# A change to a kernel

A Trainium2 kernel in Tile. Each change is traced through the code before it is run; then its result is given, and at the end why.

## The inputs

From the reference program:

~~~python
D_MODEL = 1024
BATCH = 1
SEQ = 512
DEPTH = 1
CHUNK = 64
MIX_WIDTH = D_MODEL
POOL_WIDTH = D_MODEL // 2
POOL_GROUPS = 4
POOL_GROUP_DIM = POOL_WIDTH // POOL_GROUPS
POOL_WINDOWS = (2, 4, 8, 16)
GDN_WIDTH = MIX_WIDTH - POOL_WIDTH
GDN_HEADS = 4
GDN_HEAD_DIM = GDN_WIDTH // GDN_HEADS
CONV_WIDTH = 4
D_FF = 4 * D_MODEL
EPS = 1e-6
IN_WIDTH = POOL_WIDTH + 4 * GDN_WIDTH + 2 * GDN_HEADS
DEPTH_2 = 2
N_MIXERS = 2
NEG_INF = -1e30
FORCE_SCORE = 1e9
N_HEADS = 16
HEAD_DIM = 64
N_KV_GROUPS = 4
HEADS_PER_GROUP = N_HEADS // N_KV_GROUPS
ATTN_WIDTH = N_HEADS * HEAD_DIM
KV_WIDTH = N_KV_GROUPS * HEAD_DIM
CMP_BLOCK = 32
CMP_STRIDE = 16
CMP_HIDDEN = 256
SEL_BLOCK = 64
SEL_TOPK = 16
WINDOW = 512
Q_BLOCK = 64
NSA_IN = ATTN_WIDTH + 6 * KV_WIDTH + 3 * N_HEADS + ATTN_WIDTH
SSM_WIDTH = D_MODEL
SSM_GROUP = 16
SSM_GROUPS = SSM_WIDTH // SSM_GROUP
SSM_STATE = 64
SCAN_CHUNK = 128
DT_MIN = 1e-3
DT_MAX = 1e-1
_drawn_inputs = setup_inputs
def setup_inputs(seed=0):
    out = dict(first_inputs(seed))
    for name, value in second_inputs(seed + 1).items():
        if name != "x":
            out[name + "_2"] = value
    return out
def setup_inputs(seed=0):
    import zlib
    import numpy as np
    out = dict(_drawn_inputs(seed))
    spreads = {}
    factors = {'norm_mix': 3.092,
     'gdn_norm': 7.112,
     'norm_mlp': 3.416,
     'l0_norm_2': 7.109,
     'l0_cmp_k_pe_2': 8.0,
     'l0_cmp_v_pe_2': 34.094,
     'l1_norm_2': 27.38,
     'l1_log_dt_2': 83.176,
     'l1_lambda_re_2': 200.0,
     'l1_lambda_im_2': 70.744,
     'l1_b_re_2': 139.92,
     'l1_b_im_2': 133.24,
     'l1_c_re_2': 130.688,
     'l1_c_im_2': 111.784,
     'final_norm_2': 23.804}
    for name, (base, spread) in spreads.items():
        noise = np.random.default_rng([zlib.crc32(name.encode()), seed]).standard_normal(out[name].shape)
        drawn = base * np.exp(spread * noise) if base else spread * noise
        out[name] = __import__('jax').numpy.asarray(drawn.astype(out[name].dtype))
    for name, factor in factors.items():
        out[name] = (out[name] * factor).astype(out[name].dtype)
    return out
~~~

## The kernel

This version passes the check below. Parts that the changes do not touch are left out, as marked.

~~~python
import math
from contextlib import ExitStack
import numpy as np
import concourse.bass as bass
import concourse.tile as tile
from concourse import mybir
F32 = mybir.dt.float32
F32R = mybir.dt.float32r
AF = mybir.ActivationFunctionType
ALU = mybir.AluOpType
AX = mybir.AxisListType
PSUM = bass.MemoryType.PSUM
EPS = 1e-6
class Kit:
    def __init__(self, tc, ctx):
        self.tc, self.nc, self.ctx = tc, tc.nc, ctx
        self.consts = ctx.enter_context(tc.tile_pool(name="consts", bufs=1))
        self.wraw = ctx.enter_context(tc.tile_pool(name="wraw", bufs=2))
        self.whl = ctx.enter_context(tc.tile_pool(name="whl", bufs=2))
        self.state = ctx.enter_context(tc.tile_pool(name="state", bufs=1))
        self.work = ctx.enter_context(tc.tile_pool(name="work", bufs=2))
        self.psd = ctx.enter_context(tc.tile_pool(name="psd", bufs=3, space=PSUM))
        nc = self.nc
        self.ones = self.consts.tile([128, 128], F32, name="ones")
        nc.vector.memset(self.ones, 1.0)
        self.eps = self.consts.tile([128, 1], F32, name="eps")
        nc.vector.memset(self.eps, EPS)
        self.hbuf = self.state.tile([128, 8, 512], F32, name="hbuf")
        self.xhbuf = self.state.tile([128, 8, 512], F32R, name="xhbuf")
        self.xlbuf = self.state.tile([128, 8, 512], F32R, name="xlbuf")
# ... lines 31 to 33 left out
    def weights(self, src, width):
        nc = self.nc
        raw = self.wraw.tile([128, width], F32, tag="raw", name="raw")
        nc.sync.dma_start(raw, src)
        hi = self.whl.tile([128, width], F32R, tag="hi", name="hi")
        lo = self.whl.tile([128, width], F32R, tag="lo", name="lo")
        nc.scalar.copy(hi, raw)
        nc.vector.tensor_tensor(lo, raw, hi.bitcast(F32), ALU.subtract)
        return hi, lo
    def mm3(self, ps, w, x, first, last, ksl=None):
        mm = self.nc.tensor.matmul
        mm(ps, w[0], x[0], start=first, stop=False)
        mm(ps, w[0], x[1], start=False, stop=False)
        mm(ps, w[1], x[0], start=False, stop=last)
    def dense(self, src, xs, tag="ps"):
        kt = len(xs)
        hi, lo = self.weights(src, kt * 128)
        ps = self.psd.tile([128, 512], F32, tag="ps", name="ps")
        for k in range(kt):
            s = slice(k * 128, (k + 1) * 128)
            self.mm3(ps, (hi[:, s], lo[:, s]), xs[k], k == 0, k == kt - 1)
        return ps
    def split(self, hi, lo, src, scale=None):
        nc = self.nc
        if scale is None:
            nc.scalar.copy(hi, src)
            nc.vector.tensor_tensor(lo, src, hi.bitcast(F32), ALU.subtract)
        else:
            nc.scalar.activation(hi, src, AF.Copy, scale=scale)
            nc.vector.scalar_tensor_tensor(lo, src, scale, hi.bitcast(F32), ALU.mult, ALU.subtract)
    def sumsq(self, tiles, permute=False):
        nc = self.nc
        acc = self.work.tile([128, 512], F32, tag="acc", name="acc", bufs=1)
        for k, t in enumerate(tiles):
# ... lines 68 to 70 left out
            sq = self.work.tile([128, 512], F32, tag="sq", name="sq")
            nc.scalar.activation(sq, t, AF.Square)
            nc.vector.tensor_tensor(acc, acc, sq, ALU.add)
        ps = self.psd.tile([128, 512], F32, tag="ps", name="ps")
# ... lines 75 to 79 left out
    def rstd_of(self, out, ps, scale, bias):
        nc = self.nc
        v = self.work.tile([128, 512], F32, tag="sq", name="v")
        nc.vector.tensor_scalar(v, ps, scale, bias, ALU.mult, ALU.add)
        y = self.work.tile([128, 512], F32, tag="sq", name="y")
        nc.scalar.activation(y, v, AF.Ln)
        nc.scalar.activation(y, y, AF.Exp, scale=-0.5)
        s = self.work.tile([128, 512], F32, tag="acc", name="s", bufs=1)
        nc.scalar.activation(s, y, AF.Square)
        nc.vector.scalar_tensor_tensor(s, v, -0.5, s, ALU.mult, ALU.mult)
        nc.vector.scalar_tensor_tensor(out, s, 1.5, y, ALU.add, ALU.mult)
    def norm(self, wcol, permute=False):
        for k in range(8):
            src, hi, lo = self.h[k], self.xhi[k], self.xlo[k]
            if permute:
                src = src.rearrange("p (n j) -> p j n", j=8)
                hi, lo = (t.rearrange("p (j n) -> p j n", j=8) for t in (hi, lo))
            self.split(hi, lo, src, wcol[:, k:k + 1])
        ps = self.sumsq(self.h, permute)
        rstd = self.work.tile([128, 512], F32, tag="rstd", name="rstd")
        self.rstd_of(rstd, ps, 1.0 / 1024, EPS)
        return rstd
    def norm2(self, w1, w2):
        nc = self.nc
        w12 = self.work.tile([128, 8], F32, name="w12", bufs=1)
        nc.vector.tensor_tensor(w12, w1, w2, ALU.mult)
        for k in range(8):
            self.split(self.xhi[k], self.xlo[k], self.h[k], w12[:, k:k + 1])
        ps = self.sumsq(self.h)
        r1 = self.work.tile([128, 512], F32, tag="rstd", name="r1")
        self.rstd_of(r1, ps, 1.0 / 1024, EPS)
        for k in range(8):
            nc.vector.scalar_tensor_tensor(self.h[k], self.h[k], w1[:, k:k + 1], r1, ALU.mult, ALU.mult)
        ps = self.sumsq(self.h)
        r2 = self.work.tile([128, 512], F32, tag="rstd", name="r2")
        self.rstd_of(r2, ps, 1.0 / 1024, EPS)
        nc.vector.tensor_tensor(r2, r2, r1, ALU.mult)
        return r2
def mlp(K, wup, wdown, wcol):
    nc = K.nc
    rstd = K.norm(wcol)
    xs = list(zip(K.xhi, K.xlo))
    with K.tc.tile_pool(name="hid", bufs=2) as hp, K.tc.tile_pool(name="mt", bufs=2) as tp:
        for q in range(4):
            hs = []
            for m in range(8):
                ps = K.dense(wup[q * 8 + m], xs)
                t = tp.tile([128, 512], F32, name="t")
                nc.vector.tensor_tensor(t, ps, rstd, ALU.mult)
                r = tp.tile([128, 512], F32, name="r")
                nc.vector.scalar_tensor_tensor(r, t, 0.0, t, ALU.max, ALU.mult)
                hi = hp.tile([128, 512], F32R, tag=f"hh{m}", name=f"hh{m}")
                lo = hp.tile([128, 512], F32R, tag=f"hl{m}", name=f"hl{m}")
                K.split(hi, lo, r)
                hs.append((hi, lo))
            for m in range(8):
                ps = K.dense(wdown[q, m], hs)
                nc.vector.tensor_tensor(K.h[m], K.h[m], ps, ALU.add)
C_ID, C_TRI, C_SAME, C_CH, C_FOLD, C_MA, C_MM, C_LEV, C_CNT, C_END = 0, 128, 256, 384, 640, 704, 768, 832, 1216, 1280
# ... lines 139 to 158 left out
def gdn_head(K, h, rstd, W, V, cst, xs, G, gw, bank, mixh, mixl):
    nc = K.nc
    mm = nc.tensor.matmul
    ident = cst[:, C_ID:C_ID + 128]
# ... lines 163 to 165 left out
    def col(t):
        return t.rearrange("p (i h) -> p i h", i=4)[:, :, h]
    def bc(t, n):
        return t[:, :, None].to_broadcast([128, 4, n])
    def each(f):
        for i in range(4):
            for x in range(2):
                f(i, halves[x], (x * 64, x * 64))
# ... lines 174 to 176 left out
    kq = gw.tile([128, 2, 512], F32, tag="kq", name="kq")
    vT = gw.tile([128, 512], F32, tag="vT", name="vT")
    cw = V["conv"]
    for which, dst in ((1, kq[:, 0, :]), (0, kq[:, 1, :]), (2, vT)):
        t = which * 4 + h
        ps = K.dense(W["win"][4 + t], xs)
        xp = gw.tile([128, 528], F32, tag="cv", name="xp", bufs=3)
        nc.gpsimd.memset(xp[:, 0:4], 0.0)
        nc.vector.tensor_tensor(xp[:, 4:516], ps, rstd, ALU.mult)
        acc = gw.tile([128, 512], F32, tag="cacc", name="cacc")
# ... lines 187 to 191 left out
    z = gw.tile([128, 512], F32, tag="z", name="z")
# ... lines 193 to 197 left out
    kt = gw.tile([128, 4, 128], F32, tag="kt", name="kt", bufs=1)
# ... lines 199 to 202 left out
    ksq = gw.tile([128, 4, 128], F32, tag="s2", name="ksq", bufs=2)
    nc.gpsimd.tensor_tensor(ksq, kt, kt, ALU.mult)
    k2 = gw.tile([128, 4], F32, tag="k2", name="k2")
    nc.vector.tensor_reduce(k2, ksq, AX.X, ALU.add)
    nc.vector.tensor_scalar(k2, k2, EPS, None, ALU.add)
    rk2 = gw.tile([128, 4], F32, tag="rk2", name="rk2")
    nc.vector.reciprocal(rk2, k2)
    rk = gw.tile([128, 4], F32, tag="rk", name="rk")
    nc.scalar.activation(rk, k2, AF.Ln)
    nc.scalar.activation(rk, rk, AF.Exp, scale=-0.5)
    nw = gw.tile([128, 4], F32, tag="nw", name="nw")
# ... lines 214 to 216 left out
    brk2 = gw.tile([128, 4], F32, tag="brk2", name="brk2")
    nc.vector.tensor_tensor(brk2, rk2, beta, ALU.mult)
    brke = gw.tile([128, 4], F32, tag="brke", name="brke")
    nc.vector.tensor_tensor(brke, brk2, eg, ALU.mult)
    brk = gw.tile([128, 4], F32, tag="brk", name="brk")
    nc.vector.tensor_tensor(brk, rk, beta, ALU.mult)
    R = gw.tile([128, 4, 256], F32, tag="R", name="R", bufs=1)
    nc.vector.tensor_tensor(R[:, :, 0:128], pv.rearrange("p (i d) -> p i d", i=4), bc(brk, 128), ALU.mult)
    nc.gpsimd.tensor_tensor(R[:, :, 128:256], kt, bc(brke, 128), ALU.mult)
    kd = gw.tile([128, 4, 128], F32, tag="kd", name="kd")
# ... lines 227 to 233 left out
    gm = gw.tile([128, 4, 128], F32, tag="s2", name="gm", bufs=2)
# ... lines 235 to 238 left out
    dif = gw.tile([128, 4, 64], F32, tag="dif", name="dif", bufs=1)
    nc.vector.tensor_tensor(dif, pd[:, 0:256].rearrange("p (i c) -> p i c", i=4), bc(gcum, 64), ALU.subtract)
    dec = gw.tile([128, 2, 4, 64], F32, tag="dec", name="dec", bufs=1)
# ... lines 242 to 246 left out
    at = gw.tile([128, 4, 64], F32, tag="at", name="at")
    nc.vector.tensor_tensor(at, pq4[:, :, 1, :], dec[:, 0], ALU.mult)
    nc.vector.tensor_tensor(dec[:, 1], dec[:, 1], bc(brk2, 64), ALU.mult)
    M = gw.tile([128, 4, 64], F32, tag="M", name="M")
    nc.vector.tensor_tensor(M, pq4[:, :, 0, :], dec[:, 1], ALU.mult)
    X, U = None, None
    foldb = fold[:, None, :].to_broadcast([128, 4, 64])
    def v4(t):
        return t.rearrange("p (i c) -> p i c", i=4)
    for n in range(6):
        lev = cst[:, None, C_LEV + 64 * n:C_LEV + 64 * n + 64].to_broadcast([128, 4, 64])
        Ms = gw.tile([128, 4, 64], F32, tag="Ms", name="Ms", bufs=3)
        nc.gpsimd.tensor_tensor(Ms, M, lev, ALU.mult)
        U2 = gw.tile([128, 4, 64], F32, tag="U", name="U", bufs=3)
        X2 = gw.tile([128, 4, 64], F32, tag="X", name="X", bufs=3) if n < 5 else None
# ... lines 262 to 266 left out
        else:
            B = gw.tile([128, 4, 64], F32, tag="B", name="B", bufs=2)
# ... lines 269 to 276 left out
        X, U = X2, U2
    sol = gw.tile([128, 4, 256], F32, tag="sol", name="sol")
# ... lines 279 to 286 left out
    AT = gw.tile([128, 2, 4, 128], F32, tag="AT", name="AT", bufs=1)
# ... lines 288 to 294 left out
    gb = gw.tile([128, 4, 128], F32, tag="s2", name="gb", bufs=2)
# ... lines 296 to 299 left out
    qc = gw.tile([128, 4, 2, 64], F32, tag="qc", name="qc")
# ... lines 301 to 310 left out
    S = None
    for n in range(8):
        i, x = n // 2, n % 2
        s = halves[x]
        if n < 7:
# ... lines 316 to 319 left out
            S2 = gw.tile([128, 128], F32, tag="S", name="S", bufs=3)
# ... lines 321 to 325 left out
        S = S2
    oT = gw.tile([128, 4, 2, 64], F32, tag="oT", name="oT", bufs=1)
# ... lines 328 to 330 left out
    sq = gw.tile([128, 512], F32, tag="gsq", name="gsq", bufs=1)
    nc.scalar.activation(sq, oTf, AF.Square, scale=128.0 ** -0.5)
    qq = gw.tile([128, 512], F32, tag="gqq", name="gqq", bufs=1)
# ... lines 334 to 336 left out
    mm(pn, K.ones, sq, start=True, stop=True)
# ... lines 338 to 341 left out
def block1(K, rstd, W, V, cst, mixh, mixl):
# ... lines 343 to 345 left out
    with tc.tile_pool(name="gq", bufs=1) as gq, tc.tile_pool(name="gw", bufs=2) as gw, \
            tc.tile_pool(name="gps", bufs=4, space=PSUM) as gps:
        def bank(name):
            return gps.tile([128, 512], F32, tag="gb", name=name)
        ahi, alo = K.weights(W["ab"], 64)
        wab = gq.tile([128, 8, 16], F32R, name="wab")
# ... lines 352 to 361 left out
        rcol = gq.tile([128, 4], F32, name="rcol")
# ... lines 363 to 366 left out
        ab0 = gq.tile([128, 4, 16], F32, name="ab0")
        nc.vector.tensor_tensor(ab0, pab[:, 0:64].rearrange("p (i c) -> p i c", i=4),
                                rcol[:, :, None].to_broadcast([128, 4, 16]), ALU.mult)
        ab = gq.tile([128, 4, 8], F32, name="ab")
        nc.vector.tensor_tensor(ab, ab0[:, :, 0:8], ab0[:, :, 8:16], ALU.add)
        beta = gq.tile([128, 4, 4], F32, name="beta")
        nc.scalar.activation(beta, ab[:, :, 4:8], AF.Sigmoid)
        y = gq.tile([128, 4, 4], F32, name="y")
        nc.vector.tensor_tensor(y, ab[:, :, 0:4], V["dtb"][:, None, :].to_broadcast([128, 4, 4]), ALU.add)
        ea = gq.tile([128, 4, 4], F32, name="ea")
        nc.scalar.activation(ea, y, AF.Abs)
        nc.scalar.activation(ea, ea, AF.Exp, scale=-1.0)
        dd = gq.tile([128, 4, 4], F32, name="dd")
        nc.vector.tensor_scalar(dd, ea, 2.0, None, ALU.add)
        nc.vector.reciprocal(dd, dd)
        sr = gq.tile([128, 4, 4], F32, name="sr")
        nc.vector.tensor_tensor(sr, ea, dd, ALU.mult)
        s2 = gq.tile([128, 4, 4], F32, name="s2")
        nc.vector.tensor_tensor(s2, sr, sr, ALU.mult)
        pl = gq.tile([128, 4, 4], F32, name="pl")
# ... lines 387 to 392 left out
        eal = gq.tile([128, 4], F32, name="eal")
        nc.scalar.activation(eal, V["alog"], AF.Exp)
        g = gq.tile([128, 16], F32, name="g")
        nc.vector.scalar_tensor_tensor(g.rearrange("p (i h) -> p i h", i=4), y, -1.0,
                                       eal[:, None, :].to_broadcast([128, 4, 4]), ALU.mult, ALU.mult)
        pg = bank("pg")
        mm(pg[:, 0:16], cst[:, C_TRI:C_TRI + 128], g, start=True, stop=True)
        mm(pg[:, 16:32], cst[:, C_SAME:C_SAME + 128], g, start=True, stop=True)
        for x in range(2):
            mm(pg[:, 32 + 16 * x:48 + 16 * x], cst[:, C_CH + 128 * x:C_CH + 128 * x + 128], g, start=True, stop=True)
        gc = gq.tile([128, 64], F32, name="gc")
        nc.vector.tensor_copy(gc, pg[:, 0:64])
        gcum = gc[:, 0:16]
        egl = gq.tile([128, 2, 4, 4], F32, name="egl")
        nc.scalar.activation(egl.rearrange("p a b c -> p (a b c)"), gc[:, 32:64], AF.Exp)
        eg = gq.tile([128, 16], F32, name="eg")
        nc.scalar.activation(eg, gcum, AF.Exp)
        ekd = gq.tile([128, 16], F32, name="ekd")
        nc.vector.tensor_tensor(ekd, gc[:, 16:32], gcum, ALU.subtract)
        nc.scalar.activation(ekd, ekd, AF.Exp)
        for h in range(4):
            gdn_head(K, h, rstd, W, V, cst, xs, {"gcum": gcum, "egl": egl, "eg": eg, "ekd": ekd, "beta": beta}, gw, bank, mixh[4 + h], mixl[4 + h])
        wp = gq.tile([128, 4, 128], F32, name="wp")
        nc.gpsimd.dma_start(wp, W["pool"])
        for gi, w in enumerate((2, 4, 8, 16)):
            ps = K.dense(W["win"][gi], xs)
            a = gw.tile([128, 528], F32, tag="cv", name="pa", bufs=3)
            b = gw.tile([128, 528], F32, tag="cv", name="pb2", bufs=3)
            c = gw.tile([128, 528], F32, tag="cv", name="pc2", bufs=3)
# ... lines 422 to 431 left out
            p = gw.tile([128, 512], F32, tag="cacc", name="pp")
            nc.vector.scalar_tensor_tensor(p, src[:, 16:528], 1.0 / w, a[:, 16:528], ALU.mult, ALU.subtract)
            nc.vector.tensor_tensor(p[:, 0:16], src[:, 16:32], cst[:, C_CNT + 16 * gi:C_CNT + 16 * gi + 16], ALU.mult)
            nc.vector.tensor_tensor(p[:, 0:16], p[:, 0:16], a[:, 16:32], ALU.subtract)
            pm = bank("pm")
# ... lines 437 to 439 left out
NEG = -float(2.0 ** 100)
def r12(v):
    m, e = np.frexp(np.asarray(v, np.float32))
    return np.ldexp(np.rint(m * 4096) / 4096, e).astype(np.float32)
def nsa_consts():
    p = np.arange(128)
    mq = np.zeros((128, 512), np.float32)
    mq[:, 384:] = np.where(p[None, :] <= p[:, None], 0.0, NEG)
    cau = np.where(p[:, None] <= p[None, :], 0.0, NEG).astype(np.float32)
    n = np.arange(32)
    t = np.arange(512)
    ok = (16 * n[None, :] + 31 <= t[:, None]) & (n[None, :] < 31)
    cm = np.where(ok, 0.0, NEG).astype(np.float32)
    nc1 = np.concatenate([mq, cau, cm.reshape(4, 128, 32).transpose(1, 0, 2).reshape(128, 128), np.eye(128, dtype=np.float32)], 1)
    ak = np.zeros((2, 8, 512), np.float32)
    ak[:, 0:2] = t
    ak[0, 4:6] = 1.0
    ak[1, 6:8] = 1.0
    akc = np.zeros((8, 4, 32), np.float32)
    akc[0:2] = 16.0 * n + 15.5
    akc[2:4] = 1.0
    slopes = np.exp2(-8.0 * np.arange(1, 17, dtype=np.float32) / 16).astype(np.float32).reshape(2, 2, 4)
    hi = r12(slopes)
    aq = np.stack([hi, slopes - hi]).reshape(2, 4, 4, 1)
    aq = np.broadcast_to(aq, (2, 4, 4, 128)).reshape(2, 4, 512)
    return {"nc1": nc1, "ak": ak, "akc": akc.reshape(8, 128), "aq": aq, "am": np.ascontiguousarray(cm.T)}
def nsa(K, rstd, W, cst):
    nc, tc = K.nc, K.tc
    mm = nc.tensor.matmul
    def move(o, i):
        nc.scalar.dma_start(o.bitcast(F32), i.bitcast(F32))
    xs = list(zip(K.xhi, K.xlo))
    mq, cau, cm, ident = cst[:, 0:512], cst[:, 512:640], cst[:, 640:768].rearrange("p (i n) -> p i n", i=4), cst[:, 768:896]
    with ExitStack() as pools:
        def pool(name, bufs, **kw):
            return pools.enter_context(tc.tile_pool(name=name, bufs=bufs, reuse_waits="tile", **kw))
        nq = pool("nq", 1)
        QS = nq.tile([128, 2, 2, 4, 4, 128], F32R, name="QS")
        K1 = [nq.tile([128, 4, 512], F32R, name=f"K1{b}") for b in range(2)]
        K2 = [nq.tile([128, 4, 512], F32R, name=f"K2{b}") for b in range(2)]
        K1c = nq.tile([128, 128], F32R, name="K1c")
        K2c = nq.tile([128, 128], F32R, name="K2c")
        Vt = nq.tile([128, 4, 512], F32, name="Vt")
        Vc = nq.tile([32, 4, 64], F32, name="Vc")
        lng = nq.tile([128, 4, 48], F32, name="lng")
        rcol = nq.tile([128, 4], F32, name="rcol")
        idr = nq.tile([128, 128], F32R, name="idr")
        nc.vector.tensor_copy(idr, ident)
        caur = nq.tile([128, 128], F32R, name="caur")
        nc.vector.tensor_copy(caur, cau)
        amr = nq.tile([32, 512], F32R, name="amr")
        nc.gpsimd.dma_start(amr, W["am"])
        for b in range(2):
            for g in range(4):
                nc.gpsimd.dma_start(K2[b][64:72, g, :], W["ak"][b])
        nc.gpsimd.dma_start(K2c[64:72, :], W["akc"])
        nw = pool("nw", 2)
        nas = pool("nas", 2, space=PSUM)
        def bank(name):
            return nas.tile([128, 512], F32, tag="sa", name=name)
        def key(b, gp):
            ps = K.dense(W["kv"][4 + b * 2 + gp], xs)
            t = K.work.tile([128, 512], F32, tag="sq", name="t")
            nc.vector.tensor_tensor(t, ps, rstd, ALU.mult)
            hi = nw.tile([128, 512], F32R, tag="hi", name="hi")
            lo = nw.tile([128, 512], F32R, tag="lo", name="lo")
            K.split(hi, lo, t)
            for g2 in range(2):
                s = slice(g2 * 64, g2 * 64 + 64)
                move(K1[b][0:64, gp * 2 + g2, :], hi[s, :])
                move(K1[b][64:128, gp * 2 + g2, :], hi[s, :])
                move(K2[b][0:64, gp * 2 + g2, :], lo[s, :])
        def query(gp):
            for r in range(4):
                ps = K.dense(W["wq"][gp * 4 + r], xs)
                t = K.work.tile([128, 512], F32, tag="sq", name="t")
                nc.vector.scalar_tensor_tensor(t, ps, 0.125, rstd, ALU.mult, ALU.mult)
                hi = nw.tile([128, 512], F32R, tag="hi", name="hi")
                lo = nw.tile([128, 512], F32R, tag="lo", name="lo")
                K.split(hi, lo, t)
                for g2 in range(2):
                    s = slice(g2 * 64, g2 * 64 + 64)
                    move(QS[0:64, gp, g2, :, r, :], hi[s, :].rearrange("p (i t) -> p i t", i=4))
                    move(QS[64:128, gp, g2, :, r, :], lo[s, :].rearrange("p (i t) -> p i t", i=4))
        sz = {}
        def gate(gp):
            sz[gp] = na.tile([128, 4, 512], F32, tag="sz", name="sz", bufs=2)
            for r in range(4):
                ps = K.dense(W["wz"][gp * 4 + r], xs)
                nc.vector.tensor_tensor(sz[gp][:, r, :], ps, rstd, ALU.mult)
                nc.scalar.activation(sz[gp][:, r, :], sz[gp][:, r, :], AF.Silu)
        with tc.tile_pool(name="np", bufs=2, reuse_waits="tile") as np_:
            pe = np_.tile([128, 2, 16], F32, name="pe", bufs=1)
            nc.gpsimd.dma_start(pe, W["pe"])
            w2 = np_.tile([128, 2, 2, 64], F32, name="w2", bufs=1)
            nc.gpsimd.dma_start(w2, W["w2"])
            KD = [np_.tile([128, 4, 528], F32, name=f"KD{c}", bufs=1) for c in range(2)]
            for c in range(2):
                nc.gpsimd.memset(KD[c][:, :, 511:528], 0.0)
                for gp in range(2):
                    ps = K.dense(W["kv"][c * 2 + gp], xs)
                    t = K.work.tile([128, 512], F32, tag="sq", name="t")
# ... lines 542 to 548 left out
            def compress(c):
                hid = bank("hid")
                for q in range(4):
                    whi, wlo = K.weights(W["w1"][c, q], 1024)
                    for k in range(4):
                        jt = q * 4 + k
                        bh = np_.tile([128, 4, 32], F32R, name="bh")
                        bl = np_.tile([128, 4, 32], F32R, name="bl")
# ... lines 557 to 564 left out
                sh = np_.tile([128, 256], F32, name="sh")
                nc.scalar.activation(sh, hid[:, 0:256], AF.Silu)
                pt = bank("pt")
                for k in range(2):
                    nc.tensor.transpose(pt[:, k * 128:k * 128 + 128], sh[:, k * 128:k * 128 + 128], ident)
                hT = np_.tile([128, 256], F32, name="hT")
                nc.vector.tensor_copy(hT, pt[:, 0:256])
                po = bank("po")
                if c == 0:
                    w2d = np_.tile([128, 2, 128], F32, name="w2d", bufs=1)
# ... lines 575 to 587 left out
            wg = np_.tile([128, 8, 96], F32R, name="wg", bufs=1)
            nc.scalar.copy(wg[:, :, 0:48], ghi.bitcast(F32).rearrange("p (k c) -> p k c", k=8))
            nc.scalar.copy(wg[:, :, 48:96], glo.bitcast(F32).rearrange("p (k c) -> p k c", k=8))
            pg = K.psd.tile([128, 512], F32, tag="ps", name="pg")
# ... lines 592 to 597 left out
            gs = np_.tile([96, 512], F32, name="gs", bufs=1)
            nc.vector.tensor_tensor(gs, pg[0:96, :], rstd[0:96, :], ALU.mult)
            pgt = bank("pgt")
            for i in range(4):
                nc.tensor.transpose(pgt[:, i * 96:i * 96 + 96], gs[:, i * 128:i * 128 + 128], ident[0:96, 0:96])
            G = np_.tile([128, 4, 48], F32, name="G", bufs=1)
            p4 = pgt[:, 0:384].rearrange("p (i c) -> p i c", i=4)
            nc.vector.tensor_copy(G, p4[:, :, 0:48])
            nc.vector.tensor_tensor(G, G, p4[:, :, 48:96], ALU.add)
            ga = np_.tile([128, 4, 48], F32, name="ga", bufs=1)
# ... lines 608 to 611 left out
            compress(1)
        na = pool("na", 2)
        query(0)
        prc = bank("prc")
# ... lines 616 to 618 left out
        pvs = [nas.tile([128, 512], F32, tag=t, name="pv") for t in ("sa", "sa", "sb", "sb")]
# ... lines 620 to 633 left out
        def first(gp, i, g2):
            g = gp * 2 + g2
            nk = 128 * (i + 1)
            q2 = Q2[gp, i, g2] = na.tile([128, 4, 128], F32R, tag="Q2", name="Q2", bufs=4)
            move(q2[0:64], QS[0:64, gp, g2, i])
            nc.gpsimd.dma_start(q2[64:66].rearrange("p r t -> p (r t)"), W["aq"][:, g, :])
            m = na.tile([128, 3, 4], F32, name="m")
            sm = na.tile([128, 3, 4], F32, name="sm")
            nm = na.tile([128, 3, 4], F32, name="nm")
# ... lines 643 to 647 left out
            sc = na.tile([128, 4, 32], F32, name="sc")
            nc.vector.tensor_tensor(sc, pc[:, 0:128].rearrange("p (r n) -> p r n", r=4),
                                    cm[:, i, None, :].to_broadcast([128, 4, 32]), ALU.add)
            nc.vector.tensor_reduce(m[:, 0, :], sc, AX.X, ALU.max)
            nc.vector.tensor_scalar(m[:, 0, :], m[:, 0, :], -1e20, None, ALU.max)
            nc.vector.tensor_tensor(sc, sc, m[:, 0, :, None].to_broadcast([128, 4, 32]), ALU.subtract)
            nc.scalar.activation(sc, sc, AF.Exp)
            nc.vector.tensor_reduce(sm[:, 0, :], sc, AX.X, ALU.add)
            for b in range(2):
                for r in range(4):
# ... lines 658 to 660 left out
                    s = K.work.tile([128, 512], F32, tag="sq", name="s")
                    nc.vector.tensor_tensor_reduce(s[:, 0:nk], o, mq[:, 512 - nk:512], 1.0, -3e38, ALU.add, ALU.max, m[:, 1 + b, r:r + 1])
                    nc.vector.tensor_scalar(nm[:, 1 + b, r:r + 1], m[:, 1 + b, r:r + 1], -1.0, None, ALU.mult)
                    nc.scalar.activation(s[:, 0:nk], s[:, 0:nk], AF.Exp, bias=nm[:, 1 + b, r:r + 1], accum_out=sm[:, 1 + b, r:r + 1])
            a = na.tile([128, 3, 4], F32, name="a")
# ... lines 666 to 669 left out
            ar = na.tile([128, 3, 4], F32R, name="ar")
            af = na.tile([128, 3, 2, 4], F32, name="af")
# ... lines 672 to 674 left out
            pt = bank("pt")
            nc.tensor.transpose(pt[0:24, 0:128], af.rearrange("p b x r -> p (b x r)"), ident)
            at = na.tile([24, 128], F32R, name="at")
            nc.vector.tensor_copy(at, pt[0:24, 0:128])
            move(q2[66:72], at)
        def scores(gp, i, g2, k1, k2, m, diag=None):
            pb = nas.tile([128, 512], F32, tag="sb", name="pb")
            q2 = Q2[gp, i, g2]
            mm(pb[0:m], k1, QS[:, gp, g2, i].rearrange("p r t -> p (r t)"), start=True, stop=False)
            mm(pb[0:m], k2, q2[0:72].rearrange("p r t -> p (r t)"), start=False, stop=diag is None)
            if diag is not None:
                mm(pb[0:m], idr[0:m, 0:m], diag[:, None, :].to_broadcast([m, 4, 128]), start=False, stop=True)
            P = na.tile([128, 512], F32, tag="P", name="P", bufs=3)
            nc.scalar.activation(P[0:m], pb[0:m], AF.Exp)
            return P
        def second(gp, i):
            acc = nas.tile([128, 512], F32, tag="acc", name="acc", bufs=1)
# ... lines 692 to 697 left out
            for b in range(2):
                for j in range(i + 1):
                    ks = slice(j * 128, j * 128 + 128)
                    Ps = [scores(gp, i, g2, K1[b][:, gp * 2 + g2, ks], K2[b][0:72, gp * 2 + g2, ks], 128, caur if j == i else None) for g2 in range(2)]
                    for g2 in range(2):
                        v = b * 256 + (gp * 2 + g2) * 64
                        mm(o[g2], Vt[:, j, v:v + 64], Ps[g2], start=False, stop=b == 1 and j == i, tile_position=(0, g2 * 64))
            og = K.work.tile([128, 4, 128], F32, tag="acc", name="og", bufs=1)
            nc.vector.tensor_tensor(og, acc.rearrange("p (r t) -> p r t", r=4), sz[gp][:, :, ts], ALU.mult)
            K.split(QS[:, gp, 0, i], QS[:, gp, 1, i], og)
        def out(gp):
            ys = [(QS[:, gp, 0, :, r, :], QS[:, gp, 1, :, r, :]) for r in range(4)]
            for m in range(8):
                ps = K.dense(W["wout"][m][:, gp * 512:gp * 512 + 512], ys)
                nc.vector.tensor_tensor(K.h[m], K.h[m], ps, ALU.add)
# ... lines 713 to 729 left out
TWO_PI = 2.0 * math.pi
MAGIC = 1.5 * 2.0 ** 23
C1 = 6.28125
C2 = float(np.ldexp(np.rint(np.ldexp(TWO_PI - C1, 20)), -20))
C3 = float(np.float32(TWO_PI - C1 - C2))
C8 = 8.0 / TWO_PI
C8H = float(np.ldexp(np.rint(np.ldexp(C8, 11)), -11))
C8L = C8 - C8H
def s5_consts():
    c = np.zeros((128, 66), np.float32)
    c[:, 0:64] = np.arange(64)
    c[:, 64] = np.where(np.arange(128) < 64, -1.0, 1.0)
    return c
def exact_exp(nc, P, out, x, name):
    shape = list(x.shape)
    k = P.tile(shape, F32, name=name + "k")
    r = P.tile(shape, F32, name=name + "r")
    m = P.tile(shape, F32, name=name + "m")
    ki = P.tile(shape, mybir.dt.int32, name=name + "i")
# ... lines 749 to 763 left out
def s5_params(K, keep, P, W, sc):
    nc = K.nc
    sg = sc[:, 64:65]
    S = {}
    def t(name, shape=(128, 64)):
        where = keep if name in ("cr", "cis", "rf1", "rf2", "q1", "q2", "rho", "phh", "phl", "hp") else P
        S[name] = where.tile(list(shape), F32, name=name)
        return S[name]
    def tt(o, a, b, op):
        nc.gpsimd.tensor_tensor(o, a, b, op)
# ... lines 774 to 882 left out
def s5(K, rstd, W, sc, ident):
# ... lines 884 to 888 left out
    with tc.tile_pool(name="sd", bufs=1, space=bass.MemoryType.DRAM) as sd, \
            tc.tile_pool(name="sz", bufs=1) as szp:
        sz = szp.tile([128, 8, 512], F32, name="szs")
        D1 = [sd.tile([128, 512], F32, name=f"D1{b}") for b in range(8)]
        D2 = [sd.tile([128, 512], F32, name=f"D2{b}") for b in range(8)]
        with tc.tile_pool(name="sp", bufs=1) as sp, ExitStack() as later:
            with tc.tile_pool(name="spt", bufs=1) as spt:
                S = s5_params(K, sp, spt, W, sc)
            sw = later.enter_context(tc.tile_pool(name="sw", bufs=2))
            sps = later.enter_context(tc.tile_pool(name="sps", bufs=4, space=PSUM))
            def bank(name):
                return sps.tile([128, 512], F32, tag="sb", name=name)
            kd = [sp.tile([16, 8, 240], F32, name=f"kd{x}") for x in range(2)]
            for x in range(2):
                nc.gpsimd.memset(kd[x][:, :, 0:112], 0.0)
            dsk = sp.tile([16, 64], F32, name="dsk")
            nc.gpsimd.dma_start(dsk, W["dsk"])
            hp = S["hp"]
            for b in range(8):
                gs = slice(b * 8, b * 8 + 8)
                def bc(t, n):
                    return t[:, gs, None].to_broadcast([128, 8, n])
                raw = sw.tile([128, 4, 8, 16], F32, name="bc4", bufs=1)
                nc.gpsimd.dma_start(raw, W["bc4"][b])
                Bb = sw.tile([128, 2, 8, 16], F32, name="Bb")
                tm = sw.tile([128, 8, 16], F32, name="tm")
# ... lines 915 to 918 left out
                F = sw.tile([128, 8, 8, 16], F32, name="F", bufs=1)
                F2 = sw.tile([128, 8, 9, 16], F32, tag="F2", name="F2", bufs=1)
# ... lines 921 to 924 left out
                V = sw.tile([128, 8, 9, 16], F32, name="V")
                V2 = sw.tile([128, 8, 9, 16], F32, tag="F2", name="V2", bufs=1)
# ... lines 927 to 930 left out
                Wt = sw.tile([128, 8, 128], F32, name="Wt")
# ... lines 932 to 936 left out
                T = sw.tile([128, 8, 128], F32, name="T")
# ... lines 938 to 943 left out
                dd = sw.tile([16, 8, 16], F32, name="dd")
# ... lines 945 to 948 left out
                f0 = sw.tile([128, 8, 64], F32, tag="f0", name="f0")
                f1 = sw.tile([128, 8, 64], F32, tag="f1", name="f1", bufs=1)
# ... lines 951 to 953 left out
                rd = sw.tile([128, 8, 64], F32, tag="m1", name="rd")
# ... lines 955 to 959 left out
                Cc = sw.tile([128, 8, 64], F32, name="Cc")
                Sn = sw.tile([128, 8, 64], F32, name="Sn")
# ... lines 962 to 965 left out
                dec = sw.tile([128, 8, 64], F32, name="dec", bufs=1)
# ... lines 967 to 969 left out
                u = sw.tile([128, 512], F32, tag="f0", name="u")
                nc.vector.tensor_tensor(u, ps, rstd, ALU.mult)
                nc.sync.dma_start(D1[b].rearrange("(j c) (g n) -> (c g) j n", j=8, n=64), u.rearrange("p (j n) -> p j n", j=8))
                Uc = sw.tile([128, 8, 64], F32, name="Uc")
# ... lines 974 to 977 left out
                m1 = sw.tile([128, 8, 64], F32, tag="m1", name="m1")
                m2 = sw.tile([128, 8, 64], F32, tag="m2", name="m2", bufs=1)
# ... lines 980 to 984 left out
                Z = sw.tile([128, 8, 64], F32, tag="Z", name="Z", bufs=1)
                nc.vector.tensor_tensor_scan(Z.rearrange("p g n -> p (g n)"), dec.rearrange("p g n -> p (g n)"),
                                             m1.rearrange("p g n -> p (g n)"), 0.0, ALU.mult, ALU.add)
                Xs = sw.tile([128, 8, 64], F32, name="Xs")
                nc.gpsimd.memset(Xs[:, :, 0:1], 0.0)
                m3 = sw.tile([128, 8, 64], F32, tag="m1", name="m3")
                m4 = sw.tile([128, 8, 64], F32, tag="m2", name="m4", bufs=1)
# ... lines 992 to 1000 left out
                yc = sw.tile([128, 512], F32, tag="f0", name="yc")
                nc.scalar.activation(yc, py, AF.Gelu_apprx_tanh)
                nc.sync.dma_start(D2[b], yc)
            for m in range(8):
                ps = K.dense(W["wz"][m], xs)
                t = sw.tile([128, 512], F32, tag="f0", name="t")
                nc.vector.tensor_tensor(t, ps, rstd, ALU.mult)
                nc.scalar.activation(sz[:, m, :], t, AF.Silu)
        with tc.tile_pool(name="so", bufs=2) as so:
            for b in range(8):
                y = so.tile([128, 512], F32, name="y")
                nc.sync.dma_start(y.rearrange("p (j n) -> p j n", j=8), D2[b].rearrange("(j c) (g n) -> (c g) j n", j=8, n=64))
                K.split(K.xhi[b], K.xlo[b], y)
            oh = [so.tile([128, 512], F32R, name=f"oh{m}", bufs=1) for m in range(8)]
            ol = [so.tile([128, 512], F32R, name=f"ol{m}", bufs=1) for m in range(8)]
            for m in range(8):
                pa = K.dense(W["wglu"][m], xs)
                pb = K.dense(W["wglu"][8 + m], xs)
                s = so.tile([128, 512], F32, name="s")
                nc.scalar.activation(s, pb, AF.Sigmoid)
                nc.gpsimd.tensor_tensor(s, s, sz[:, m, :], ALU.mult)
                o = so.tile([128, 512], F32, name="o")
# ... lines 1023 to 1028 left out
def hybrid_stack(tc, W, out):
    nc = tc.nc
    with ExitStack() as ctx:
        K = Kit(tc, ctx)
        vec = K.consts.tile([128, VEC], F32, name="vec")
        nc.gpsimd.dma_start(vec, W["vec"])
        col = {n: vec[:, a:b] for n, (a, b) in VCOLS.items()}
        for k in range(8):
            nc.scalar.dma_start(K.h[k], W["x"][k * 128:(k + 1) * 128, :])
        rstd = K.norm(col["norm_mix"])
        with tc.tile_pool(name="mix", bufs=1) as mx:
            cst = mx.tile([128, C_END], F32, name="cst")
            nc.gpsimd.dma_start(cst, W["cst"])
            mh = [mx.tile([128, 512], F32R, name=f"mh{k}") for k in range(8)]
            ml = [mx.tile([128, 512], F32R, name=f"ml{k}") for k in range(8)]
            V = {"conv": col["conv_w"].rearrange("p (t j) -> p t j", j=4), "pscale": col["pool_scale"],
                 "gdn": col["gdn_norm"], "alog": col["a_log"], "dtb": col["dt_bias"]}
            block1(K, rstd, {"win": W["win"], "ab": W["ab"], "pool": W["pool"]}, V, cst, mh, ml)
            for m in range(8):
                ps = K.dense(W["wout"][m], list(zip(mh, ml)))
                nc.vector.tensor_tensor(K.h[m], K.h[m], ps, ALU.add)
        mlp(K, W["wup"], W["wdown"], col["norm_mlp"])
        rstd = K.norm2(col["norm_final"], col["l0_norm"])
        with tc.tile_pool(name="nc1", bufs=1) as cp:
            nc1 = cp.tile([128, 896], F32, name="nc1")
            nc.gpsimd.dma_start(nc1, W["nc1"])
            nsa(K, rstd, {k[2:]: v for k, v in W.items() if k.startswith("n_")}, nc1)
        rstd = K.norm(col["l1_norm"], permute=True)
        with tc.tile_pool(name="sc", bufs=1) as cp:
            sc = cp.tile([128, 66], F32, name="sc")
            nc.gpsimd.dma_start(sc, W["sc"])
            idn = cp.tile([128, 128], F32, name="idn")
            nc.gpsimd.dma_start(idn, W["cst"][:, C_ID:C_ID + 128])
            s5(K, rstd, {k[2:]: v for k, v in W.items() if k.startswith("s_")}, sc, idn)
        ps = K.sumsq(K.h)
        rstd = K.work.tile([128, 512], F32, tag="rstd", name="rstd")
        K.rstd_of(rstd, ps, 1.0 / 1024, EPS)
        for k in range(8):
            o = K.work.tile([128, 512], F32, tag="sq", name="o")
            nc.vector.scalar_tensor_tensor(o, K.h[k], col["final_norm"][:, k:k + 1], rstd, ALU.mult, ALU.mult)
            nc.sync.dma_start(out[k * 128:(k + 1) * 128, :], o)
VCOLS, VEC = {}, 0
# ... lines 1071 to 1074 left out
def arrange(i):
    def tw(w):
        return w.reshape(w.shape[0] // 128, 128, -1, 128).transpose(2, 1, 0, 3).reshape(w.shape[1] // 128, 128, -1)
    def cols(v):
        return v.reshape(-1, 128).T
    def bro(v):
        return np.broadcast_to(v.reshape(1, -1), (128, v.size))
    def hperm(w):
        return w.reshape(w.shape[0], 2, 2, 4, 64).transpose(0, 1, 3, 2, 4).reshape(w.shape[0], 1024)
    def cg(w):
        return w.reshape(w.shape[0], 8, 8, 16).transpose(0, 1, 3, 2).reshape(w.shape[0], 1024)
    o = {"x": i["x"][0].T, "cst": const_array(), "sc": s5_consts()}
    o["vec"] = np.concatenate([
        cols(i["norm_mix"][0]), i["conv_w"][0].reshape(4, 12, 128).transpose(2, 1, 0).reshape(128, 48), cols(i["pool_scale"][0]),
        cols(i["gdn_norm"][0]), bro(i["a_log"][0]), bro(i["dt_bias"][0]), cols(i["norm_mlp"][0]), cols(i["norm_final"]),
        cols(i["l0_norm_2"]), cols(i["l1_norm_2"]), cols(i["final_norm_2"])], 1)
    wi = i["w_in"][0]
    o["win"] = tw(wi[:, :2560])
    o["ab"] = wi[:, 2560:].reshape(8, 128, 8).transpose(1, 0, 2).reshape(128, 64)
    o["pool"] = i["w_pool"][0].transpose(1, 0, 2)
    o["wout"] = tw(i["w_out"][0])
    o["wup"] = tw(i["w_up"][0])
    o["wdown"] = np.stack([tw(i["w_down"][0][q * 1024:(q + 1) * 1024]) for q in range(4)])
    n = nsa_consts()
    o["nc1"] = n.pop("nc1")
    wi = i["l0_w_in_2"]
    n["wq"] = tw(hperm(wi[:, :1024]))
    n["kv"] = tw(np.concatenate([wi[:, 1024:1536], wi[:, 1536:1792], wi[:, 2048:2304]], 1))
    n["wv"] = np.concatenate([wi[:, 1792:2048], wi[:, 2304:2560]], 1).reshape(4, 2, 128, 512).transpose(0, 2, 1, 3).reshape(4, 128, 1024)
    n["gates"] = wi[:, 2560:2608].reshape(8, 128, 48).transpose(1, 0, 2).reshape(128, 384)
    n["wz"] = tw(hperm(wi[:, 2608:]))
    n["pe"] = np.stack([i[f"l0_cmp_{c}_pe_2"].reshape(16, 128).T for c in "kv"], 1)
    n["w1"] = np.stack([i[f"l0_cmp_{c}_w1_2"].reshape(4, 4, 128, 256).transpose(0, 2, 1, 3).reshape(4, 128, 1024) for c in "kv"])
    n["w2"] = np.stack([i[f"l0_cmp_{c}_w2_2"].reshape(2, 128, 64).transpose(1, 0, 2) for c in "kv"], 1)
    n["wout"] = tw(hperm(i["l0_w_out_2"].T).T)
    o.update({"n_" + k: v for k, v in n.items()})
    p = {k: i["l1_" + k + "_2"] for k in ("w_in", "log_dt", "lambda_re", "lambda_im", "b_re", "b_im", "c_re", "c_im", "d", "w_glu", "w_out")}
    br, bi, cr, ci = (p["b_re"].transpose(1, 0, 2), p["b_im"].transpose(1, 0, 2), p["c_re"].transpose(2, 0, 1), p["c_im"].transpose(2, 0, 1))
    bc4 = np.stack([np.concatenate(t, 0) for t in ((br, bi), (bi, br), (cr, ci), (ci, cr))], 1)
    o["s_bc4"] = bc4.reshape(128, 4, 8, 8, 16).transpose(2, 0, 1, 3, 4)
    o["s_par"] = np.stack([bro(p["log_dt"]), np.concatenate([p["lambda_re"].T] * 2, 0), np.concatenate([p["lambda_im"].T] * 2, 0)], 1)
    o["s_dsk"] = p["d"].T
# ... lines 1117 to 1121 left out
def kernel(**inputs):
# ... lines 1123 to 1126 left out
    for name, a in arrange({k: np.asarray(v) for k, v in inputs.items()}).items():
        arrays[f"in_{name}_dram"] = a
        aps[name] = nc.dram_tensor(f"in_{name}_dram", a.shape, mybir.dt.from_np(a.dtype), kind="ExternalInput").ap()
    out = nc.dram_tensor("out_0_dram", (1024, 512), F32, kind="ExternalOutput").ap()
# ... lines 1131 to 1135 left out
~~~

## The check

Each version is built for the chip and then run in the instruction-level simulator with its race detector on. The run must end, and the outputs must be finite and agree with the reference within bounds. A version can fail by a data race, a semaphore race, a deadlock, NaN or inf, wrong values, a read of memory that it has not written, or a refusal by the build. The simulator fills memory that was never written with NaN and refuses most reads of bytes that still belong to an earlier tile. Tile gives a tile its slot at its first write; tiles of one tag take their slots in the order in which the code first writes them, while other ready work may be reordered; a deadlock over slots is found when the kernel is built.

## Change 1, to the kernel above

~~~diff
--- before.py
+++ after.py
@@ -499,7 +499,7 @@
             return nas.tile([128, 512], F32, tag="sa", name=name)
         def key(b, gp):
             ps = K.dense(W["kv"][4 + b * 2 + gp], xs)
-            t = K.work.tile([128, 512], F32, tag="sq", name="t")
+            t = nw.tile([128, 512], F32, tag="t", name="t")
             nc.vector.tensor_tensor(t, ps, rstd, ALU.mult)
             hi = nw.tile([128, 512], F32R, tag="hi", name="hi")
             lo = nw.tile([128, 512], F32R, tag="lo", name="lo")
@@ -512,7 +512,7 @@
         def query(gp):
             for r in range(4):
                 ps = K.dense(W["wq"][gp * 4 + r], xs)
-                t = K.work.tile([128, 512], F32, tag="sq", name="t")
+                t = nw.tile([128, 512], F32, tag="t", name="t")
                 nc.vector.scalar_tensor_tensor(t, ps, 0.125, rstd, ALU.mult, ALU.mult)
                 hi = nw.tile([128, 512], F32R, tag="hi", name="hi")
                 lo = nw.tile([128, 512], F32R, tag="lo", name="lo")
@@ -538,7 +538,7 @@
                 nc.gpsimd.memset(KD[c][:, :, 511:528], 0.0)
                 for gp in range(2):
                     ps = K.dense(W["kv"][c * 2 + gp], xs)
-                    t = K.work.tile([128, 512], F32, tag="sq", name="t")
+                    t = nw.tile([128, 512], F32, tag="t", name="t")
                     nc.vector.tensor_tensor(t, ps, rstd, ALU.mult)
                     for g2 in range(2):
                         src = t[g2 * 64:g2 * 64 + 64, :]
@@ -645,7 +645,7 @@
                 o = pc[:, r * 32:r * 32 + 32]
                 mm(o, QS[:, gp, g2, i, r, :], K1c[:, g * 32:g * 32 + 32], start=True, stop=False)
                 mm(o, q2[0:66, r, :], K2c[0:66, g * 32:g * 32 + 32], start=False, stop=True)
-            sc = na.tile([128, 4, 32], F32, name="sc")
+            sc = na.tile([128, 4, 32], F32, name="sc", bufs=1)
             nc.vector.tensor_tensor(sc, pc[:, 0:128].rearrange("p (r n) -> p r n", r=4),
                                     cm[:, i, None, :].to_broadcast([128, 4, 32]), ALU.add)
             nc.vector.tensor_reduce(m[:, 0, :], sc, AX.X, ALU.max)
@@ -674,7 +674,7 @@
             nc.vector.tensor_copy(af[:, :, 0, :], ar.bitcast(F32))
             pt = bank("pt")
             nc.tensor.transpose(pt[0:24, 0:128], af.rearrange("p b x r -> p (b x r)"), ident)
-            at = na.tile([24, 128], F32R, name="at")
+            at = na.tile([24, 128], F32R, name="at", bufs=1)
             nc.vector.tensor_copy(at, pt[0:24, 0:128])
             move(q2[66:72], at)
         def scores(gp, i, g2, k1, k2, m, diag=None):
~~~

### Trace

1. The diff, hunk by hunk.
- `key`: `t` moves from `K.work` tag `sq` to pool `nw` tag `t`; [128,512] F32, 2048 B per partition.
- `query`: the same move, same tag and shape.
- KD loop: the same move again.
- `first`: `sc` gets `bufs=1` in `na` (was 2); 512 B.
- `first`: `at` gets `bufs=1` in `na` (was 2); 512 B.

2. Names and writers. Does every `t` have a writer before its first read? `nw = pool("nw", 2)` precedes `key`, `query` and the KD loop. `tensor_tensor(t, ps, rstd, ...)` or `scalar_tensor_tensor(t, ps, 0.125, rstd, ...)` fills all 512 columns first. Operands are one PSUM input and one SBUF input on VectorE, legal. The KD readers partly lie in omitted lines; the printed `src = t[g2 * 64:...]` stays inside the tile.

3. Slots of `nw` tag `t`. `query(0)`: r=0 takes slot 0, r=1 slot 1, r=2 reuses slot 0 once the r=0 `K.split` has read it, r=3 slot 1. Readers are `nc.scalar.copy(hi, src)` and the subtract; the moves read `hi` and `lo`, not `t`. No later `t` is needed to release a slot, so no cycle arises.

4. `sc` with one slot. Could a second generation be needed while the first lives? Within one `first`, `sc` is written, reduced, shifted in place, passed through Exp and summed. Any use in the omitted normalisation lines stays in the same call, unless a reference is kept; none is printed. First trip takes slot 0; every later trip waits for those reads. That costs overlap only.

5. `at` with one slot. It is written by `tensor_copy(at, pt[0:24, 0:128])` and read by `move(q2[66:72], at)`, a DMA on the scalar queue. The next write must wait for that DMA's completion, which Tile's dependency generates. The move needs the fresh `q2`, whose four slots are unaltered. Closed by the move being the sole printed reader.

6. Space. Two slots of 2048 B add 4096 B; the cuts return 1024 B, and only in `na`. Does the stack still fit? Allocation is padded to 32 B per partition.
- consts: ones 512, eps 32, vec 8+48+4+1+4+4+8*5 = 109 columns, 436 padded to 448; 992.
- wraw: 2 x 4096 = 8192. whl: 4 x 4096 = 16384.
- state: 3 x 16384 = 49152.
- work: acc 2048, sq 4096, rstd 4096, w12 32; 10272.
- nc1: 3584.
Sum so far: 88576.

7. `nq`: QS 8192 elements = 32768; K1 16384; K2 16384; K1c and K2c 1024; Vt 8192; Vc 1024; lng 768; rcol 32; idr and caur 1024; amr 2048. Sum 79648. `nw`: hi 4096, lo 4096, t 4096 = 12288. Base below the inner pools: 88576 + 79648 + 12288 = 180512.

8. `np` open: pe 128, w2 1024, KD 16896, bh 1024, bl 1024, sh 2048, hT 2048, w2d 1024, wg 3072, gs 2048, G 768, ga 768 = 31872. Total 212384. The Trainium skill's SBUF page puts usable space at 224 KiB less 16 KiB of descriptor scratch, about 208 KiB, or 212992. That leaves 608 B, before anything allocated in omitted lines.

9. `na` open, with `np` closed: sz 2 x 8192 = 16384; Q2 4 x 2048 = 8192; m, sm, nm 48 padded to 64, twice each, 384; sc 512; a 128; ar 128; af 192; at 512; P 3 x 2048 = 6144. Sum 32576. Total 180512 + 32576 = 213088, which is 96 B above 212992.

10. Does the same count admit the earlier version? There `nw` is 8192 and `na` is 33600: 176416 + 33600 = 210016, inside by 2976 B. Net growth in this phase is 3072 B, exceeding that slack by 96 B. Unseen allocations can only enlarge the total. The margin rests on padding: unpadded sizes save 28+12+16+160 = 216 B, which would leave 120 B free. The stated padding is 32 B.

11. Weighing. Slot order, readers and operands hold for all five edits. The space sum is the one item that fails, found at build time before any instruction runs. Its margin is slim and the limit is known only approximately, so the forecast is a refusal for lack of SBUF in the `na` phase, with a real remaining chance of a pass.

Verdict before the run: the build refuses it (chance of passing: 36 in 100).

### Result

The version was refused by the build.

~~~text
ValueError: Not enough space for pool "na" with 31.8125 kb per partition, max_allocated=0 in MemoryType.SB. There was 31.5625 kb per partition left
  Pool allocated at kernel.py:475
  line 1132, in kernel: hybrid_stack(tc, aps, out)
  line 1031, in hybrid_stack: with ExitStack() as ctx:
~~~

## Trying a fix

Step 9 found it: its 32576 B for `na` are the message's 31.8125 kb. The 31.5625 kb left are 32320 B, so `na` must shed 256 B. Single slots for `m`, `sm`, `nm` and `af` free 288 B; `t` keeps both `nw` slots.

~~~diff
--- before.py
+++ after.py
@@ -638,7 +638,7 @@
             move(q2[0:64], QS[0:64, gp, g2, i])
             nc.gpsimd.dma_start(q2[64:66].rearrange("p r t -> p (r t)"), W["aq"][:, g, :])
-            m = na.tile([128, 3, 4], F32, name="m")
-            sm = na.tile([128, 3, 4], F32, name="sm")
-            nm = na.tile([128, 3, 4], F32, name="nm")
+            m = na.tile([128, 3, 4], F32, name="m", bufs=1)
+            sm = na.tile([128, 3, 4], F32, name="sm", bufs=1)
+            nm = na.tile([128, 3, 4], F32, name="nm", bufs=1)
             pc = bank("pc")
             for r in range(4):
@@ -669,5 +669,5 @@
             nc.vector.tensor_tensor(a, a, m, ALU.subtract)
             ar = na.tile([128, 3, 4], F32R, name="ar")
-            af = na.tile([128, 3, 2, 4], F32, name="af")
+            af = na.tile([128, 3, 2, 4], F32, name="af", bufs=1)
             nc.vector.tensor_copy(ar, a)
             nc.vector.tensor_tensor(af[:, :, 1, :], a, ar.bitcast(F32), ALU.subtract)
~~~

`na` falls from 32576 to 32288 B, 32 B under the space left. The four tiles are local to `first`, and their printed readers end before the next call's first writes, so one slot adds waits but likely no cycle. The risks are a left-out line that keeps one of them, and the `np` phase, whose printed tiles take 31872 of the same 32320 B. Both look smaller than the chance of a pass. Chance of passing: 88 in 100.

The patched version passed the check.

The run confirms that the printed `na` tiles then fit, as did `np`; it was not run on a chip. The patch cures the fault for the check and keeps the change. It gives up the second slot, and so possible overlap, of four tiles, none tested alone. "`na` must shed 256 B" is too strong: freeing space in pools below would also do. Inside `na`, `P` with `bufs=2` would free 2048 B.

## Why change 1 failed

All pools open at once must fit together in one partition, each tag counted as its slots times its padded bytes. The message agrees with that count for `na` and gives the space left for it, and the limit of about 208 KiB is from the Trainium skill's SBUF page. Before the change, 36416 B were left for an `na` of 33600 B, and that spare of 2816 B protected these lines; the net growth was 3072 B.

On a chip. The build refuses this version, so no program exists and nothing reaches a chip.

The trace in hindsight. Steps 6, 7 and 9 decided it; the sum for `na` in step 9 is exact.

Step 8: "That leaves 608 B"; by the message it is 448 B. Step 9: "96 B above 212992"; the shortage is 256 B. Step 10: "inside by 2976 B" is 2816 B, and "exceeding that slack by 96 B" is 256 B. All come from one gap of 160 B beneath `na`: the printed tiles give 180512 B, while 212992 - 32320 gives 180672 B. It is likely in left-out lines or reserved space; no run shows which.

Step 10 also says "The margin rests on padding" and that unpadded sizes "would leave 120 B free". The request equals the padded sum. An unpadded `na` of 32416 B would still be 96 B more than the space reported; with the 56 B of padding printed below it also saved, the shortage would be 40 B. The padding of the printed tiles thus does not account for the refusal. No second fault showed: the patched version passed.

To carry over. When tiles move from a shared tag into a new tag of a pool that stays open, add up slots times padded bytes for every pool open together. Near the limit, compare the net growth with the spare, and expect left-out lines to take some of it.
